# A change to a kernel

A Trainium2 kernel in raw Bass. Each change is traced through the code before it is run; then its result is given, and at the end why.

## The inputs

From the reference program:

~~~python
D_MODEL = 1024
BATCH = 1
SEQ = 512
DEPTH = 1
HEAD_DIM = 64
N_Q_HEADS = D_MODEL // HEAD_DIM
N_KV_HEADS = N_Q_HEADS // 4
D_CONV = D_MODEL
CONV_WIDTH = 3
WINDOW = 128
BLOCK = 128
D_FF = ((8 * D_MODEL // 3 + 127) // 128) * 128
EPS = 1e-6
SPLITS = [D_CONV, D_CONV, D_CONV,
          N_Q_HEADS * HEAD_DIM, N_KV_HEADS * HEAD_DIM, N_KV_HEADS * HEAD_DIM,
          D_MODEL, D_MODEL]
D_IN = sum(SPLITS)
kernel_name = "hybrid_gated_conv_swa_encoder_block"
_drawn_inputs = setup_inputs
def setup_inputs(seed: int = 0) -> dict:
    key = jax.random.key(seed)
    ks = jax.random.split(key, 16)
    nrm = jax.random.normal
    f32 = jnp.float32
    L, D = DEPTH, D_MODEL
    return {
        "x": nrm(ks[0], (BATCH, SEQ, D), f32),
        "c": nrm(ks[1], (BATCH, D), f32),
        "w_ada": nrm(ks[2], (L, D, 6 * D), f32) * (0.5 * D ** -0.5),
        "b_ada": nrm(ks[3], (L, 6 * D), f32) * 0.01,
        "norm1_gain": 1.0 + 0.02 * nrm(ks[4], (L, D), f32),
        "w_in": nrm(ks[5], (L, D, D_IN), f32) * D ** -0.5,
        "conv_w": nrm(ks[6], (L, CONV_WIDTH, D_CONV), f32) * CONV_WIDTH ** -0.5,
        "q_gain": 1.0 + 0.02 * nrm(ks[7], (L, HEAD_DIM), f32),
        "k_gain": 1.0 + 0.02 * nrm(ks[8], (L, HEAD_DIM), f32),
        "sink": 0.5 * nrm(ks[9], (L, N_Q_HEADS), f32),
        "w_o": nrm(ks[10], (L, D, D), f32) * D ** -0.5,
        "norm2_gain": 1.0 + 0.02 * nrm(ks[11], (L, D), f32),
        "w_up": nrm(ks[12], (L, D, 2 * D_FF), f32) * D ** -0.5,
        "ffn_conv_w": nrm(ks[13], (L, CONV_WIDTH, D_FF), f32) * CONV_WIDTH ** -0.5,
        "ffn_conv_b": 0.01 * nrm(ks[14], (L, D_FF), f32),
        "w_down": nrm(ks[15], (L, D_FF, D), f32) * D_FF ** -0.5,
    }
def setup_inputs(seed=0):
    import zlib
    import numpy as np
    out = dict(_drawn_inputs(seed))
    spreads = {}
    factors = {'b_ada': 4.606,
     'norm1_gain': 7.692,
     'q_gain': 200.0,
     'k_gain': 200.0,
     'sink': 8.0,
     'norm2_gain': 64.0,
     'ffn_conv_b': 200.0}
    for name, (base, spread) in spreads.items():
        noise = np.random.default_rng([zlib.crc32(name.encode()), seed]).standard_normal(out[name].shape)
        drawn = base * np.exp(spread * noise) if base else spread * noise
        out[name] = __import__('jax').numpy.asarray(drawn.astype(out[name].dtype))
    for name, factor in factors.items():
        out[name] = (out[name] * factor).astype(out[name].dtype)
    return out
~~~

## The kernel

This version passes the check below. Parts that the changes do not touch are left out, as marked.

~~~python
import concourse.bass as bass
from concourse import mybir
from contextlib import ExitStack
import numpy as np
class Tally:
    def __init__(self, eng, sem):
        self.eng, self.sem, self.n, self.turn = eng, sem, 0, 0
    def enter(self, i, per):
        self.start, self.per, self.turn = self.n, per, i * per
    def leave(self, turns):
        assert self.n - self.start == self.per, (self.n - self.start, self.per)
        self.n, self.turn = self.start + turns * self.per, 0
    def inc(self, ins):
        ins.then_inc(self.sem, 1)
        self.n += 1
    def link(self, ins):
        self.inc(ins)
        self.eng.wait_ge(self.sem, self.turn + self.n)
def encoder_block(nc, x, c, w_ada, b_ada, norm1_gain, w_in, conv_w, q_gain, k_gain, sink, w_o,
                  norm2_gain, w_up, ffn_conv_w, ffn_conv_b, w_down, out):
    fp32, f32r = mybir.dt.float32, mybir.dt.float32r
    ALU, ACT, AX = mybir.AluOpType, mybir.ActivationFunctionType, mybir.AxisListType
    MUL, ADD, SUB, MAX = ALU.mult, ALU.add, ALU.subtract, ALU.max
    P = 128
    S, D = x.shape[1], x.shape[2]
    KT = D // P
    NB = S // P
    HD = q_gain.shape[1]
    H = D // HD
    KV = H // 4
    HG = H // KV
    FF = w_down.shape[1]
    FT = FF // P
    PC = 2 * P
    EPS = 1e-6
    BAND = 3 * P
    MASKED = -1e35
    GELU_C, GELU_S = 0.044715, float(np.sqrt(2 / np.pi))
    RS = 1.0 / np.sqrt(HD)
    COL_B, COL_C, COL_U, COL_Q = 0, D, 2 * D, 3 * D
    COL_K = 4 * D
    COL_V = COL_K + KV * HD
    COL_GA = COL_V + KV * HD
    COL_GB = COL_GA + D
    MIX = [COL_Q, COL_C, COL_U, COL_B, COL_GA, COL_GB]
    NM = len(MIX)
    P_MIX = 2
    P_WO = P_MIX + NM * KV
    P_UP = P_WO + D // PC
    P_DOWN = P_UP + 2 * (FF // PC)
    CH = [8, 8, FT - 16]
    P_END = P_DOWN + len(CH) * (D // PC)
    PA_C, PA_B, PA_G1, PA_G2, PA_CW = 0, KT, 7 * KT, 8 * KT, 9 * KT
    PA_QG, PA_KG = 12 * KT, 12 * KT + 1
    ROWS1 = 12 * KT + 2
    PA_FW, PA_FB = ROWS1, ROWS1 + 3 * FT
    ROWS2 = 4 * FT
    HT = KT // 2
    RING = 8
    PE_ADA = [0, 1, KT]
    DVE_ADA = [n for n in range(2 * KT) if n not in PE_ADA]
    G0 = len(DVE_ADA)
    def k_rows(w):
        return w[0].rearrange("(k p) n -> p k n", p=P)
    wi, wo, wu, wd = k_rows(w_in), k_rows(w_o), k_rows(w_up), k_rows(w_down)
    out_v = out[0].rearrange("(b p) n -> p b n", p=P)
    ctx = ExitStack()
    with ctx:
        def sb(name, shape, dt=fp32, into=ctx):
            return into.enter_context(nc.sbuf_tensor(name, shape, dt))
        def sem(name):
            return ctx.enter_context(nc.semaphore(name))
        h_hi = sb("h_hi", [P, KT, S], f32r)
        h_lo = sb("h_lo", [P, KT, S], f32r)
        xT = sb("xT", [P, KT, S])
# ... lines 76 to 81 left out
        c_act = sb("c_act", [P, 2, KT])
        ident = sb("ident", [P, P])
        ones = sb("ones", [P, P])
# ... lines 85 to 89 left out
        b_buf = sb("b_buf", [P, 2, S])
        y_buf = sb("y_buf", [P, 2, S])
        pad_f = sb("pad_f", [P, 2 * (S + 2)])
        pad = [pad_f[:, u * (S + 2):(u + 1) * (S + 2)] for u in range(2)]
        start = ExitStack()
        x_nat = sb("x_nat", [P, NB, D], into=start)
        hT = sb("hT", [P, KT, S], into=start)
        ada0 = sb("ada0", [P, RING, 2, D // 2], into=start)
        acc0 = sb("acc0", [P, 2, 2, D // 2], into=start)
        c_b = sb("c_b", [P, 2, P], into=start)
        start.close()
        mixer = ExitStack()
        merged = sb("merged", [P, KT, S], into=mixer)
        k_st = sb("k_st", [P, 2, KV, S], f32r, into=mixer)
        v_nat = sb("v_nat", [P, NB, KV * HD], into=mixer)
        q_st = sb("q_st", [P, HG, S], f32r, into=mixer)
# ... lines 106 to 121 left out
        def hb(k):
            return (a_buf, y_buf)[k % 4 // 2][:, k % 2, :]
        par_rows = w_raw[:, 1, :, :].rearrange("p k n -> p (k n)")
        bank = [ctx.enter_context(nc.psum_tensor(f"bank{i}", [P, S], fp32)) for i in range(8)]
        SC, TB, OB, MB = (2, 3), (4, 5), 6, 7
# ... lines 127 to 137 left out
        lo_ready = sem("lo_ready")
        units_done = sem("units_done")
        par_t, par_c = sem("par_transposed"), sem("par_copied")
        c_t, c_th = sem("c_transposed"), sem("c_tanh")
        x_sq = sem("x_squared")
        xd_done, xr_done = sem("x_diag"), sem("x_rstd_spread")
        cb_done, pe_ada, mod_read, amp_done = sem("c_spread"), sem("ada_used_by_pe"), sem("mod_read"), sem("amp_done")
        xt_done, xt_out = sem("x_transposed"), sem("xt_copied")
        gemv_done, mod_done = sem("gemv_done"), sem("mod_summed")
        h_lo_pool = sem("h_low_by_pool")
        h_f, h_h, h_ready = sem("h_float"), sem("h_high"), sem("h_ready")
        var_ready, root_ready = sem("var_ready"), sem("root_ready")
        kn_ready, kt_done, kh_done, kl_done = sem("k_normed"), sem("k_transposed"), sem("k_high"), sem("k_low")
# ... lines 151 to 167 left out
        def at(i, per, n):
            return n if i is None else i * per + n
        TS = [[0, 1], [2, 3, 4], [5, 6, 7], [8, 9]]
        NT = 10
        STEPS, STEPS_UP = 38, 8
        block = ctx.enter_context(nc.Block())
        @block.sync
        def _(sp):
            def load(i, per, n, src):
                if n >= 2:
                    sp.wait_ge(lo_ready, at(i, 2 * per, 2 * n - 2))
                sp.dma_start(w_raw[:, n % 2, 0:src.shape[1], :], src).then_inc(w_in_slot[n % 2], 16)
# ... lines 180 to 196 left out
            for n in range(2 * KT):
                a, k = n // KT, n % KT
                m = n - RING
                if m in PE_ADA:
                    sp.wait_ge(pe_ada, PE_ADA.index(m) + 1)
                elif m >= 0:
                    sp.wait_ge(gemv_done, DVE_ADA.index(m) + 1)
                sp.dma_start(ada0[:, n % RING],
                             w_ada[0, k * P:(k + 1) * P, 0:2 * D].rearrange("p (s n) -> p s n", s=2)[
                                 :, :, a * (D // 2):(a + 1) * (D // 2)]).then_inc(ada0_in[n % RING], 16)
                if n == 3:
                    parameters()
# ... lines 209 to 212 left out
            with sp.Fori(1, KV + 1) as g1:
                g = g1 - 1
                for n in range(NM):
                    load(g, NM, P_MIX + n, wi[:, :, bass.ds(g1 * PC + (MIX[n] - PC), PC)])
                    for k in ([], [], [0, 1, 2, 3], [4, 5, 6], [7], [])[n]:
                        sp.wait_ge(gemv_done, g * KT + (G0 + k - 1))
                        sp.dma_start(ada[:, k % 2, :],
                                     w_ada[0, k * P:(k + 1) * P, bass.ds(g1 * D + D, D)]).then_inc(ada_in[k % 2], 16)
# ... lines 221 to 232 left out
        def _(pool):
            steps = Tally(pool, pool_done)
            def low(i, per, n):
                for u in range(2):
                    pool.wait_ge(hi_ready, at(i, 2 * per, 2 * n + u + 1))
                    pool.tensor_tensor(w_lo[:, n % 2, u], w_raw[:, n % 2, :, u * P:(u + 1) * P],
                                       w_hi[:, n % 2, u], SUB).then_inc(lo_ready, 1)
            steps.link(pool.memset(ident[:, :], 0.0))
            pool.affine_select(out=ident[:, :], in_=ident[:, :], compare_op=ALU.not_equal, fill=1.0, base=0,
                               pattern=[[-1, P]], channel_multiplier=1).then_inc(const_done, 1)
            pool.memset(ones[:, :], 1.0).then_inc(const_done, 1)
            pool.iota(ndist[:, :], pattern=[[-1, BAND]], base=P, channel_multiplier=1,
                      allow_small_or_imprecise_dtypes=True).then_inc(const_done, 1)
            pool.wait_ge(dist_done, 1)
            steps.link(pool.affine_select(out=ndist[:, :], in_=ndist[:, :], compare_op=ALU.is_ge, fill=MASKED,
                                          base=2 * P, pattern=[[-1, BAND]], channel_multiplier=1))
            steps.link(pool.affine_select(out=ndist[:, :], in_=ndist[:, :], compare_op=ALU.is_ge, fill=MASKED,
                                          base=0, pattern=[[1, BAND]], channel_multiplier=-1))
            low(None, 0, 0)
            for k in range(1, HT):
                pool.wait_ge(h_h, k + 1)
                pool.wait_ge(h_f, k + 1)
                pool.tensor_tensor(h_lo[:, k, :], hb(k), h_hi[:, k, :], SUB).then_inc(h_lo_pool, 1)
            pool.wait_ge(h_ready, HT + 1)
            for h in range(HG):
                slope = float(np.float32(2.0 ** (-8.0 * (h + 1) / H)))
                pool.tensor_scalar(bias[:, h, :], ndist[:, :], slope, 1.0, MUL, MUL).then_inc(bias_done, 1)
            pool.wait_ge(lo_ready, 4)
            low(None, 0, 2)
            with pool.Fori(0, KV) as g:
                for n in range(NM):
                    if n == 5:
                        pool.wait_ge(score_free, g * (NB * HG) + (NB * HG + 2))
                    low(g, NM, P_MIX + n + 1)
                    if n == 5:
                        pool.tensor_scalar(bias[:, :, :], bias[:, :, :], 2.0 ** (-8 * HG // H), 1.0,
                                           MUL, MUL).then_inc(bias_done, 1)
            for k in range(KT - 2):
                pool.wait_ge(m_hi, k + 1)
                pool.tensor_tensor(h_lo[:, k, :], merged[:, k, :], h_hi[:, k, :], SUB).then_inc(m_lo, 1)
            for n in range(P_WO + 1, P_UP + 2):
                low(None, 0, n)
# ... lines 275 to 280 left out
        def _(act):
            steps = Tally(act, act_done)
            def high(i, per, n, units=(0, 1)):
                act.wait_ge(w_in_slot[n % 2], at(i, 16 * per // 2, 16 * (n // 2) + 16))
                if n >= 2:
                    act.wait_ge(units_done, at(i, 2 * per, 2 * n - 2))
                for u in units:
                    act.activation(w_hi[:, n % 2, u], w_raw[:, n % 2, :, u * P:(u + 1) * P],
                                   ACT.Copy).then_inc(hi_ready, 1)
            act.wait_ge(c_t, 1)
            act.activation(c_act[:, 1, :], bank[5][:, 0:KT], ACT.Tanh, scale=0.5).then_inc(c_th, 1)
            def table_of_roots():
                act.activation(st[:, 7, 0:1], ones[:, 0:1], ACT.Sqrt)
# ... lines 294 to 300 left out
            def root(i, per, n, cols, src, dst):
                act.wait_ge(var_ready, at(i, per, n + 1))
                act.activation(st[:, dst, 0:cols], st[:, src, 0:cols], ACT.Sqrt).then_inc(root_ready, 1)
            root(None, 0, 0, NB, 1, 2)
            for m in range(KT):
                act.wait_ge(xt_done, m + 1)
                act.activation(xT[:, m, :], bank[m % 4][:, :], ACT.Copy).then_inc(xt_out, 1)
            act.wait_ge(par_t, 2)
            for t, (r0, n) in enumerate(((0, ROWS1), (ROWS1, ROWS2))):
                act.activation(par[:, r0:r0 + n], bank[5][:, (t + 1) * P:(t + 1) * P + n], ACT.Copy).then_inc(par_c, 1)
            high(None, 0, 0)
            for k in range(KT):
                act.wait_ge(amp_done, k // HT + 1)
                act.activation(h_hi[:, k, :], hT[:, k, :], ACT.Identity, bias=mod[:, k:k + 1],
                               scale=amp[:, 0, k:k + 1]).then_inc(h_h, 1)
            high(None, 0, 1)
            act.wait_ge(units_done, 2)
            act.wait_ge(h_ready, HT + 1)
            for b in range(NB):
                act.activation(k_nat[:, b * PC:(b + 1) * PC], bank[b][:, 0:PC], ACT.Copy).then_inc(g_act, 1)
            high(None, 0, 2)
            root(None, 0, 1, NB * KV, 1, 2)
            act.wait_ge(units_done, 4)
            act.activation(v_nat[:, 2, :], bank[6][:, 0:PC], ACT.Copy).then_inc(o_free, 1)
            for j in range(KV):
                act.wait_ge(score_free, j // 2 + 1)
                a = (j % 2) * HD
                for o in range(2):
                    act.activation(k_st[o * HD:(o + 1) * HD, 0, j, :], k_T[a:a + HD, j // 2, :],
                                   ACT.Copy).then_inc(kh_done, 1)
            with act.Fori(0, KV) as g:
                U = 2 * P_MIX
                def unit(n):
                    act.wait_ge(units_done, g * (2 * NM) + (U + n + 1))
                def query(u):
                    unit(u)
                    act.wait_ge(mix_free, g * 2 + 2)
                    act.activation(y_buf[:, u, :], bank[u][:, :], ACT.Copy).then_inc(g_act, 1)
                    act.wait_ge(g_act, g * 8 + (NB + u + 1))
                    for o in range(2):
                        r = slice(o * HD, (o + 1) * HD)
                        act.activation(q_st[r, 2 * u + o, :], y_buf[r, u, :], ACT.Copy).then_inc(q_hi, 1)
                def squares(u):
                    act.wait_ge(ssq_done, g * 2 + (u + 1))
                    act.activation(b_buf[:, u, :], bank[TB[u]][:, :], ACT.Square).then_inc(q_sq, 1)
                def conv_c(u):
                    unit(2 + u)
                    act.activation(a_buf[:, u, :], bank[u][:, :], ACT.Copy).then_inc(g_act, 1)
                def exps(b):
                    w = BAND if 0 < b < NB - 1 else 2 * P
                    act.wait_ge(shift_ready, g * NB + (b + 1))
                    for h in range(HG):
                        act.activation(prob[:, b % 2, h, 0:w], prob[:, b % 2, h, 0:w], ACT.Exp,
                                       bias=sm[:, 1, b, h:h + 1], accum_out=sm[:, 3, b, h:h + 1]).then_inc(exp_done, 1)
                    act.activation(sm[:, 4, b, :], sm[:, 2, b, :], ACT.Exp).then_inc(exp_done, 1)
                def turned_high(ts):
                    for t in ts:
                        act.wait_ge(t_done, g * NT + (t + 1))
                        act.activation(pt_hi[:, t % 2, :], bank[TB[t % 2]][:, :], ACT.Copy).then_inc(pt_h, 1)
                def heads_out(b):
                    act.wait_ge(pv_done, g * NB + (b + 1))
                    for o in range(2):
                        r = slice(o * HD, (o + 1) * HD)
                        act.activation(y_buf[r, :, b * P:(b + 1) * P],
                                       bank[OB][r, :].rearrange("p (u o q) -> p u o q", u=2, o=2)[:, :, o, :],
                                       ACT.Copy, scale=0.5).then_inc(o_free, 1)
                def gate(n):
                    unit(n)
                    if n >= 10:
                        act.wait_ge(ma_done, g * 2 + (n - 9))
                    act.activation(b_buf[:, n % 2, :], bank[n % 2][:, :], ACT.Tanh, scale=0.5).then_inc(g_act, 1)
                high(g, NM, P_MIX + 1)
                query(0)
# ... lines 374 to 424 left out
            with act.Fori(0, FF // PC) as j:
                U = 2 * P_UP
                for u in range(2):
                    act.wait_ge(units_done, j * 4 + (U + u + 1))
                    act.activation(pad[u][:, 1:S + 1], bank[2 + u][:, :], ACT.Copy).then_inc(a_free, 1)
                high(j, 2, P_UP + 2)
                for u in range(2):
                    act.wait_ge(conv_done, j * 2 + (u + 1))
                    act.activation(b_buf[:, u, :], a_buf[:, u, :], ACT.Square).then_inc(f_sq, 1)
                for u in range(2):
                    act.wait_ge(z_done, j * 2 + (u + 1))
# ... lines 436 to 438 left out
            def store(q):
                stage = stages[q % 2]
                if q >= 2:
                    act.wait_ge(out_dma[q % 2], 16)
                for u in range(2):
                    act.wait_ge(yt_done, 2 * q + u + 1)
                    act.activation(stage[:, :, u * P:(u + 1) * P],
                                   bank[4 + 2 * (q % 2) + u][:, :].rearrange("p (b n) -> p b n", b=NB),
                                   ACT.Copy).then_inc(a_free, 1)
                act.wait_ge(a_free, 2 + 2 * FF // PC + 2 * q + 2)
                act.dma_start(out_v[:, :, q * PC:(q + 1) * PC], stage).then_inc(out_dma[q % 2], 16)
# ... lines 450 to 464 left out
        def _(pe):
            def three(dst, w_h, w_l, rhs_hi, rhs_lo, first, last):
                pe.matmul(dst, w_h, rhs_hi, start=first, stop=False)
                pe.matmul(dst, w_h, rhs_lo, start=False, stop=False)
                return pe.matmul(dst, w_l, rhs_hi, start=False, stop=last)
# ... lines 470 to 474 left out
            for m in range(KT):
                if m >= 4:
                    pe.wait_ge(xt_out, m - 3)
                for b in range(NB):
                    mm = pe.transpose(bank[m % 4][:, b * P:(b + 1) * P], x_nat[:, b, m * P:(m + 1) * P], ident[:, :])
                mm.then_inc(xt_done, 1)
                if m == 3:
                    pe.wait_ge(const_done, 2)
                    pe.wait_ge(xd_done, NB)
                    pe.matmul(bank[4][:, :], ones[:, :], y_buf[:, 1, :], start=True, stop=True).then_inc(xr_done, 1)
            def ada_product(n):
                k = n % KT
                pe.wait_ge(ada0_in[n % RING], 16 * (n // RING) + 16)
                for s in range(2):
                    mm = pe.matmul(bank[6 + s][:, :], c_b[:, k, :], ada0[:, n % RING, s, :],
                                   start=(k == 0), stop=(n + 1 not in PE_ADA))
                mm.then_inc(pe_ada, 1)
            def mod_turn(a):
                pe.wait_ge(gemv_done, sum(n < (a + 1) * KT for n in DVE_ADA))
                for s in range(2):
                    for f in range(HT):
                        mm = pe.transpose(bank[4 + s][:, f * P:(f + 1) * P], acc0[:, a, s, f * P:(f + 1) * P],
                                          ident[:, :])
                    mm.then_inc(mod_done, 1)
            pe.wait_ge(cb_done, 2)
            for n in PE_ADA[:2]:
                ada_product(n)
            pe.wait_ge(par_in, 16 * 10)
            for t, n in enumerate((ROWS1, ROWS2)):
                pe.transpose(bank[5][:, (t + 1) * P:(t + 1) * P + n], par_rows[0:n, t * P:(t + 1) * P],
                             ident[0:n, 0:n]).then_inc(par_t, 1)
            def token_major(n, ks):
                for k in ks:
                    if 1 <= k < HT:
                        pe.wait_ge(h_lo_pool, k)
                    else:
                        pe.wait_ge(h_ready, max(k - HT + 2, 1))
                    for b in range(NB):
                        dst = bank[4 * n + b][:, 0:PC].rearrange("p (u n) -> p u n", u=2)
                        t = slice(b * P, (b + 1) * P)
                        mm = three(dst, h_hi[:, k, t], h_lo[:, k, t], w_hi[:, n, :, k, :], w_lo[:, n, :, k, :],
                                   k == 0, k == KT - 1)
                        if k == KT - 1 and b >= 2:
                            mm.then_inc(units_done, 1)
            pe.wait_ge(par_c, 2)
            mod_turn(0)
            ada_product(PE_ADA[2])
            pe.wait_ge(lo_ready, 2)
            token_major(0, range(HT))
            mod_turn(1)
            token_major(0, range(HT, KT))
            pe.wait_ge(lo_ready, 4)
            token_major(1, range(KT))
            pe.wait_ge(kn_ready, 1)
            for f in range(2):
                for b in range(NB):
                    mm = pe.transpose(bank[SC[f]][:, b * P:(b + 1) * P],
                                      k_nat[:, b * PC + f * P:b * PC + (f + 1) * P], ident[:, :])
                mm.then_inc(kt_done, 1)
            with pe.Fori(0, KV) as g:
                def unit_waits(n):
                    pe.wait_ge(lo_ready, g * (2 * NM) + (2 * P_MIX + n + 1))
                    if n in (6, 7, 8, 9):
                        pe.wait_ge(g_dve, g * 4 + (n - 5))
                    else:
                        pe.wait_ge(g_act, g * 8 + {0: 3, 1: 4, 2: 5, 3: 6, 4: 7, 5: 8, 10: 9, 11: 10}[n])
                def unit_half(n, a):
                    s, u = (n // 2) % 2, n % 2
                    for k in range(4 * a, 4 * a + 4):
                        mm = three(bank[u][:, :], w_hi[:, s, u, k, :], w_lo[:, s, u, k, :],
                                   h_hi[:, k, :], h_lo[:, k, :], k == 0, k == KT - 1)
                    if a:
                        mm.then_inc(units_done, 1)
                def query_turn(u):
                    pe.wait_ge(g_act, g * 8 + (NB + u + 1))
                    pe.wait_ge(t_free, g * NT + 2)
                    for b in range(NB):
                        mm = pe.transpose(bank[TB[u]][:, b * P:(b + 1) * P], y_buf[:, u, b * P:(b + 1) * P],
                                          ident[:, :])
                    mm.then_inc(ssq_done, 1)
                def scores(b, hs):
                    j0, j1 = max(b - 1, 0) * P, min(b + 2, NB) * P
                    for h in hs:
                        pe.wait_ge(q_lo, g * HG + (h + 1))
                        pe.wait_ge(score_free, g * (NB * HG) + (b * HG + h + 1))
                        dst = bank[SC[h % 2]][:, 0:j1 - j0]
                        for p in range(2):
                            mm = pe.matmul(dst, q_st[:, h, b * P:(b + 1) * P],
                                           k_st[:, p, bass.ds(g, 1), j0:j1].rearrange("p a n -> p (a n)"),
                                           start=(p == 0), stop=(p == 1))
                        mm.then_inc(s_done, 1)
                def turn(b, i):
                    t = TS[b][i]
                    pe.wait_ge(p_ready, g * (NB * HG) + (b * HG + HG))
                    pe.wait_ge(t_free, g * NT + (t + 1))
                    for h in range(HG):
                        mm = pe.transpose(bank[TB[t % 2]][:, h * P:(h + 1) * P],
                                          prob[:, b % 2, h, i * P:(i + 1) * P], ident[:, :])
                    mm.then_inc(t_done, 1)
                def values(b, i):
                    t = TS[b][i]
                    pe.wait_ge(t_free, g * NT + (t + 3))
                    if i == 0:
                        pe.wait_ge(v_staged, g * 2 + 2)
                        pe.wait_ge(o_free, g * (2 * NB) + (2 * b + 1))
                    kb = max(b - 1, 0) + i
                    last = i == len(TS[b]) - 1
                    mm = three(bank[OB][:, :], v_hi[:, kb], v_lo[:, kb], pt_hi[:, t % 2, :], pt_lo[:, t % 2, :],
                               i == 0, last)
                    if last:
                        mm.then_inc(pv_done, 1)
                def ada_turn(a):
                    pe.wait_ge(gemv_done, g * KT + (G0 + KT))
                    pe.wait_ge(m_free, g * 2 + (a + 1))
                    for f in range(HT):
                        mm = pe.transpose(bank[MB][:, f * P:(f + 1) * P],
                                          acc[:, (a * HT + f) * P:(a * HT + f + 1) * P], ident[:, :])
                    mm.then_inc(mod_done, 1)
# ... lines 593 to 617 left out
            def tile_k(n, u, k, dst, rhs, k_off, first, last):
                return three(bank[dst][:, :], w_hi[:, n % 2, u, k, :], w_lo[:, n % 2, u, k, :],
                             rhs[0][:, k_off + k, :], rhs[1][:, k_off + k, :], first, last)
            def arriving(i, per, n, banks, rhs, arrival):
                pe.wait_ge(lo_ready, at(i, 2 * per, 2 * n + 2))
                for k in range(KT):
                    pe.wait_ge(*arrival(k))
                    for u in range(2):
                        mm = tile_k(n, u, k, banks[u], rhs, 0, k == 0, k == KT - 1)
                        if k == KT - 1:
                            mm.then_inc(units_done, 1)
            def pair(i, per, n, banks, rhs, kn=8, k_off=0, first=True, last=True):
                for u in range(2):
                    pe.wait_ge(lo_ready, at(i, 2 * per, 2 * n + u + 1))
                    for k in range(kn):
                        mm = tile_k(n, u, k, banks[u], rhs, k_off, first and k == 0, last and k == kn - 1)
                    mm.then_inc(units_done, 1)
            arriving(None, 0, P_WO, (0, 1), (h_hi, h_lo),
                     lambda k: (m_lo, k + 1) if k < KT - 2 else (m_lo_dve, k + 3 - KT))
# ... lines 637 to 640 left out
            for b in range(NB):
                mm = pe.transpose(bank[0][:, b * P:(b + 1) * P], y_buf[:, 0, b * P:(b + 1) * P], ident[:, :])
            mm.then_inc(ss_done, 1)
            pe.wait_ge(diag_done, NB)
            pe.matmul(bank[1][:, :], ones[:, :], y_buf[:, 1, :], start=True, stop=True).then_inc(r_done, 1)
            with pe.Fori(0, FF // PC) as j:
                pe.wait_ge(a_free, j * 2 + 2)
# ... lines 648 to 650 left out
            with pe.Fori(0, 2) as i:
                def turn_out(q):
                    for u in range(2):
                        pe.wait_ge(ffn_tiles, i * 4 + (FT + 2 * q + u + 1))
                        pe.wait_ge(a_free, i * 4 + (2 + FT - 2 + 2 * q))
                        for b in range(NB):
                            mm = pe.transpose(bank[4 + 2 * q + u][:, b * P:(b + 1) * P],
                                              (a_buf, y_buf)[q][:, u, b * P:(b + 1) * P], ident[:, :])
                        mm.then_inc(yt_done, 1)
                for q in range(2):
                    for cc in range(3):
# ... lines 662 to 671 left out
        def _(dve):
            steps = Tally(dve, dve_done)
            def rsqrt(i, per, n, cols, ss, scale, dst, fold=1.0):
                v, s, r, t = (st[:, m, 0:cols] for m in (1, 2, 3, 4))
                dve.tensor_scalar(v, ss, scale, EPS, MUL, ADD).then_inc(var_ready, 1)
                dve.wait_ge(root_ready, at(i, per, n + 1))
                steps.link(dve.reciprocal(r, s))
                steps.link(dve.tensor_tensor(t, r, r, MUL))
                steps.link(dve.tensor_tensor(t, t, v, MUL))
                steps.link(dve.tensor_scalar(t, t, -0.5 * fold, 1.5 * fold, MUL, ADD))
                steps.link(dve.tensor_tensor(dst, r, t, MUL))
            for u in range(2):
                dve.memset(pad_f[:, u * (S + 2):(u + 1) * (S + 2)], 0.0).then_inc(mix_free, 1)
            dve.wait_ge(const_done, 3)
            steps.link(dve.tensor_scalar(a_buf[:, 0, 0:BAND], ndist[:, :], -1.0, None, MUL))
            dve.tensor_tensor(ndist[:, :], ndist[:, :], a_buf[:, 0, 0:BAND], ALU.min).then_inc(dist_done, 1)
            dve.wait_ge(c_th, 1)
            steps.link(dve.scalar_tensor_tensor(c_act[:, 0, :], c_act[:, 1, :], 1.0, bank[5][:, 0:KT], ADD, MUL))
            steps.link(dve.tensor_scalar(c_act[:, 0, :], c_act[:, 0, :], 0.5, None, MUL))
            for k in range(2):
                dve.tensor_scalar(c_b[:, k, :], ones[:, :], c_act[:, 0, k:k + 1], 1.0 / P, MUL, MUL).then_inc(cb_done, 1)
            dve.wait_ge(x_sq, NB)
            rsqrt(None, 0, 0, NB, st[:, 0, 0:NB], 1.0 / D, st[:, 5, 0:NB])
            for b in range(NB):
                dve.tensor_scalar(y_buf[:, 1, b * P:(b + 1) * P], ident[:, :], st[:, 5, b:b + 1], None,
                                  MUL).then_inc(xd_done, 1)
            def gemv0(n):
                a, k = n // KT, n % KT
                i = DVE_ADA.index(n)
                dve.wait_ge(ada0_in[n % RING], 16 * (n // RING) + 16)
                if n - 1 in PE_ADA:
                    dve.wait_ge(pe_ada, 1 + PE_ADA.index(n - 1))
                    for s in range(2):
                        ins = dve.scalar_tensor_tensor(acc0[:, a, s], ada0[:, n % RING, s], c_act[:, 0, k:k + 1],
                                                       bank[6 + s][:, :], MUL, ADD)
                        if s == 0:
                            ins.then_inc(mod_read, 1)
                    ins.then_inc(gemv_done, 1)
                else:
                    if n - 2 in PE_ADA:
                        dve.wait_ge(mod_read, a + 1)
                    dve.wait_ge(gemv_done, i)
                    dve.scalar_tensor_tensor(acc0[:, a], ada0[:, n % RING], c_act[:, 0, k:k + 1], acc0[:, a],
                                             MUL, ADD).then_inc(gemv_done, 1)
            def normed(k):
                dve.wait_ge(xt_out, k + 1)
                dve.wait_ge(xr_done, 1)
                steps.inc(dve.tensor_tensor(hT[:, k, :], xT[:, k, :], bank[4][:, :], MUL))
            def mods(a):
                for s in range(2):
                    dve.wait_ge(mod_done, 2 * a + s + 1)
                    steps.inc(dve.tensor_reduce(mod[:, s * KT + a * HT:s * KT + (a + 1) * HT],
                                                bank[4 + s][:, :].rearrange("p (f n) -> p f n", n=P), AX.X, ADD))
                dve.wait_ge(dve_done, steps.n)
                m2, b2 = (t.rearrange("p (s k) -> p s k", s=2)[:, :, a * HT:(a + 1) * HT]
                          for t in (mod[:, 0:2 * KT], par[:, PA_B:PA_B + 2 * KT]))
                dve.wait_ge(par_c, 2)
                steps.link(dve.tensor_tensor(m2, m2, b2, ADD))
                dve.scalar_tensor_tensor(amp[:, 0, a * HT:(a + 1) * HT], mod[:, KT + a * HT:KT + (a + 1) * HT], 1.0,
                                         par[:, PA_G1 + a * HT:PA_G1 + (a + 1) * HT], ADD, MUL).then_inc(amp_done, 1)
                dve.wait_ge(amp_done, a + 1)
            def modulated(k):
                if k >= 4:
                    if k == 4:
                        dve.wait_ge(h_ready, 1)
                    else:
                        dve.wait_ge(h_lo_pool, k - 4)
                dve.tensor_scalar(hb(k), hT[:, k, :], amp[:, 0, k:k + 1], mod[:, k:k + 1], MUL, ADD).then_inc(h_f, 1)
            def h_low(k):
                dve.wait_ge(h_f, k + 1)
                dve.wait_ge(h_h, k + 1)
                dve.tensor_tensor(h_lo[:, k, :], hb(k), h_hi[:, k, :], SUB).then_inc(h_ready, 1)
            for n, ks in zip(DVE_ADA, ([0], [1, 2], [3, 4], [5, 6], [7], [])):
                gemv0(n)
                for k in ks:
                    normed(k)
            mods(0)
            for k in range(HT):
                modulated(k)
                if k == 0:
                    gemv0(DVE_ADA[KT - 2])
                    h_low(0)
            for n in DVE_ADA[KT - 1:]:
                gemv0(n)
            mods(1)
            for k in range(HT, KT):
                modulated(k)
                if k > HT:
                    h_low(k - 1)
# ... lines 761 to 790 left out
            with dve.Fori(0, KV) as g:
                steps.enter(g, STEPS)
                def gemv(k):
                    dve.wait_ge(ada_in[k % 2], g * (8 * KT) + (16 * (k // 2) + 16))
                    if k == 0:
                        ins = dve.tensor_scalar(acc[:, :], ada[:, 0, :], c_act[:, 0, 0:1], None, MUL)
                    else:
                        dve.wait_ge(gemv_done, g * KT + (G0 + k))
                        ins = dve.scalar_tensor_tensor(acc[:, :], ada[:, k % 2, :], c_act[:, 0, k:k + 1], acc[:, :],
                                                       MUL, ADD)
                    ins.then_inc(gemv_done, 1)
                def stage_values():
                    v = v_nat[:, :, bass.ds(g * HD, HD)]
                    for o in range(2):
                        steps.inc(dve.tensor_scalar(v_hi[:, :, o, :], v, 1.0, None, MUL))
                    dve.wait_ge(dve_done, steps.turn + steps.n)
                    for o in range(2):
                        dve.tensor_tensor(v_lo[:, :, o, :], v, v_hi[:, :, o, :], SUB).then_inc(v_staged, 1)
                def query_low(u):
                    dve.wait_ge(q_hi, g * HG + (2 * u + 2))
                    for o in range(2):
                        r, w = slice(o * HD, (o + 1) * HD), slice((1 - o) * HD, (2 - o) * HD)
                        dve.tensor_tensor(q_st[w, 2 * u + o, :], y_buf[r, u, :], q_st[r, 2 * u + o, :],
                                          SUB).then_inc(q_lo, 1)
                def query_sums(u):
                    dve.wait_ge(q_sq, g * 2 + (u + 1))
                    steps.link(dve.tensor_reduce(st[:, 0, :].rearrange("p (b h) -> p b h", b=NB)[:, :, 2 * u:2 * u + 2],
                                                 b_buf[:, u, :].rearrange("p (b h d) -> p b h d", b=NB, h=2),
                                                 AX.X, ADD))
                def query_norm():
                    rsqrt(g, 1, 2, NB * HG, st[:, 0, :], 1.0 / HD, sm[:, 6, :, :].rearrange("p b h -> p (b h)"), RS)
                def ada_sums(a):
                    dve.wait_ge(mod_done, g * 2 + (4 + a + 1))
                    dve.tensor_reduce(st[:, 7, a * HT:(a + 1) * HT],
                                      bank[MB][:, :].rearrange("p (f n) -> p f n", n=P), AX.X, ADD).then_inc(m_free, 1)
                def take(b, hs):
                    w = P * len(TS[b])
                    c0 = P if b == 0 else 0
                    for h in hs:
                        dve.wait_ge(s_done, g * (NB * HG) + (b * HG + h + 1))
                        if b == 0 and h == 0:
                            dve.wait_ge(bias_done, g + HG)
                        dve.scalar_tensor_tensor(prob[:, b % 2, h, 0:w], bank[SC[h % 2]][:, 0:w], sm[:, 6, b, h:h + 1],
                                                 bias[:, h, c0:c0 + w], MUL, ADD).then_inc(score_free, 1)
                def shift(b):
                    w = P * len(TS[b])
                    dve.wait_ge(score_free, g * (NB * HG) + (b * HG + HG + 2))
                    steps.link(dve.tensor_reduce(sm[:, 0, b, :], prob[:, b % 2, :, 0:w], AX.X, MAX))
                    steps.link(dve.tensor_tensor(sm[:, 0, b, :], sm[:, 0, b, :], sink_b[:, bass.ds(g * HG, HG)], MAX))
                    steps.link(dve.tensor_scalar(sm[:, 1, b, :], sm[:, 0, b, :], -1.0, None, MUL))
                    dve.tensor_tensor(sm[:, 2, b, :], sm[:, 1, b, :], sink_b[:, bass.ds(g * HG, HG)],
                                      ADD).then_inc(shift_ready, 1)
                def normalise(b):
                    w = P * len(TS[b])
                    dve.wait_ge(exp_done, g * (NB * (HG + 1)) + (b + 1) * (HG + 1))
                    steps.link(dve.tensor_tensor(sm[:, 5, b, :], sm[:, 3, b, :], sm[:, 4, b, :], ADD))
                    steps.link(dve.reciprocal(sm[:, 5, b, :], sm[:, 5, b, :]))
                    for h in range(HG):
                        dve.tensor_scalar(prob[:, b % 2, h, 0:w], prob[:, b % 2, h, 0:w], sm[:, 5, b, h:h + 1], None,
                                          MUL).then_inc(p_ready, 1)
                def turned_low(ts):
                    for t in ts:
                        dve.wait_ge(pt_h, g * NT + (t + 1))
                        dve.tensor_tensor(pt_lo[:, t % 2, :], bank[TB[t % 2]][:, :], pt_hi[:, t % 2, :],
                                          SUB).then_inc(t_free, 1)
                def conv_in(u):
                    dve.wait_ge(units_done, g * (2 * NM) + (2 * P_MIX + 4 + u + 1))
                    dve.wait_ge(g_act, g * 8 + (NB + 3 + u))
                    dve.tensor_tensor(pad[u][:, 1:S + 1], bank[u][:, :], a_buf[:, u, :], MUL).then_inc(g_dve, 1)
                def taps(u):
                    def w(tap):
                        return par[:, bass.ds(g * 2 + (PA_CW + tap * KT + u), 1)]
                    dve.wait_ge(g_dve, g * 4 + (u + 1))
                    steps.link(dve.tensor_scalar(a_buf[:, u, :], pad[u][:, 0:S], w(0), None, MUL))
                    for tap in (1, 2):
                        steps.link(dve.scalar_tensor_tensor(a_buf[:, u, :], pad[u][:, tap:tap + S], w(tap),
                                                            a_buf[:, u, :], MUL, ADD))
                def conv_out(u):
                    dve.wait_ge(units_done, g * (2 * NM) + (2 * P_MIX + 6 + u + 1))
                    dve.scalar_tensor_tensor(a_buf[:, u, :], bank[u][:, :], 0.5, a_buf[:, u, :],
                                             MUL, MUL).then_inc(g_dve, 1)
                def gate_a(u):
                    dve.wait_ge(g_dve, g * 4 + (u + 3))
                    dve.wait_ge(g_act, g * 8 + (NB + 5 + u))
                    dve.scalar_tensor_tensor(a_buf[:, u, :], b_buf[:, u, :], 1.0, a_buf[:, u, :],
                                             ADD, MUL).then_inc(ma_done, 1)
                def merge(u):
                    dve.wait_ge(g_act, g * 8 + (NB + 7 + u))
                    dve.wait_ge(ma_done, g * 2 + (u + 1))
                    steps.link(dve.scalar_tensor_tensor(b_buf[:, u, :], b_buf[:, u, :], 1.0, y_buf[:, u, :], ADD, MUL))
                    dve.tensor_tensor(merged[:, bass.ds(g * 2 + u, 1), :].rearrange("p a n -> p (a n)"),
                                      b_buf[:, u, :], a_buf[:, u, :], ADD).then_inc(mix_free, 1)
# ... lines 883 to 959 left out
            def h2_low(f):
                dve.wait_ge(h2_h, f + 1)
                dve.scalar_tensor_tensor(h_lo[:, f, :], a_buf[:, f % 2, :], mod[:, 3 * KT + f:3 * KT + f + 1],
                                         h_hi[:, f, :], ADD, SUB).then_inc(h2_ready, 1)
# ... lines 964 to 974 left out
                    def w(row):
                        return par[:, bass.ds(j * 2 + (row + u), 1)]
# ... lines 977 to 1009 left out
def square_add(dve, f, sum_done, y_buf, b_buf, ADD):
    if f == 0:
        return
    if f == 1:
        ins = dve.tensor_tensor(y_buf[:, 0, :], b_buf[:, 0, :], b_buf[:, 1, :], ADD)
    else:
        dve.wait_ge(sum_done, f - 1)
        ins = dve.tensor_tensor(y_buf[:, 0, :], y_buf[:, 0, :], b_buf[:, f % 2, :], ADD)
    ins.then_inc(sum_done, 1)
_INS = ["x", "c", "w_ada", "b_ada", "norm1_gain", "w_in", "conv_w", "q_gain", "k_gain", "sink", "w_o",
        "norm2_gain", "w_up", "ffn_conv_w", "ffn_conv_b", "w_down"]
def kernel(**inputs):
# ... lines 1022 to 1027 left out
    for name in _INS:
        a = _np.ascontiguousarray(inputs[name])
        arrays[f"in_{name}_dram"] = a
        args.append(nc.dram_tensor(f"in_{name}_dram", a.shape, _mybir.dt.from_np(a.dtype), kind="ExternalInput").ap())
    shape = inputs["x"].shape
    out = nc.dram_tensor("out_0_dram", shape, _mybir.dt.float32, kind="ExternalOutput").ap()
# ... lines 1034 to 1037 left out
~~~

## The check

Each version is built for the chip and then run in the instruction-level simulator with its race detector on. The run must end, and the outputs must be finite and agree with the reference within bounds. A version can fail by a data race, a semaphore race, a deadlock, NaN or inf, wrong values, a read of memory that it has not written, or a refusal by the build. The simulator fills memory that was never written with NaN and refuses most reads of bytes that still belong to an earlier tile. The race detector takes semaphore waits and drains, with what follows from them, as order. Queue order serves between TensorE's matmuls and transposes, except in the row-tile case below; on another engine it does not order a compute instruction's write after an earlier compute instruction's read, whatever the distance. It also counts as data races, when nothing orders them, two engines on one PSUM bank and 32-partition quadrant, reads included; two matmuls from different row tiles of one tiling mode into one bank and quadrant; and two Pool instructions in which different Q7 cores both read or both write the same 16 partitions, the cores being counted from each operand's start partition. A wait on an engine's compute instruction covers its earlier compute instructions. Most reads of SBUF or PSUM bytes last written under another tensor's name are refused, padding included.

## Change 1, to the kernel above

~~~diff
--- before.py
+++ after.py
@@ -57,7 +57,7 @@
     ROWS2 = 4 * FT
     HT = KT // 2
     RING = 8
-    PE_ADA = [0, 1, KT]
+    PE_ADA = [KT]
     DVE_ADA = [n for n in range(2 * KT) if n not in PE_ADA]
     G0 = len(DVE_ADA)
     def k_rows(w):
@@ -96,7 +96,7 @@
         hT = sb("hT", [P, KT, S], into=start)
         ada0 = sb("ada0", [P, RING, 2, D // 2], into=start)
         acc0 = sb("acc0", [P, 2, 2, D // 2], into=start)
-        c_b = sb("c_b", [P, 2, P], into=start)
+        c_b = sb("c_b", [P, P], into=start)
         start.close()
         mixer = ExitStack()
         merged = sb("merged", [P, KT, S], into=mixer)
@@ -141,6 +141,7 @@
         c_t, c_th = sem("c_transposed"), sem("c_tanh")
         x_sq = sem("x_squared")
         xd_done, xr_done = sem("x_diag"), sem("x_rstd_spread")
+        r_copy, xr_pool = sem("x_rstd_copied"), sem("x_normed_by_pool")
         cb_done, pe_ada, mod_read, amp_done = sem("c_spread"), sem("ada_used_by_pe"), sem("mod_read"), sem("amp_done")
         xt_done, xt_out = sem("x_transposed"), sem("xt_copied")
         gemv_done, mod_done = sem("gemv_done"), sem("mod_summed")
@@ -248,6 +249,10 @@
                                           base=2 * P, pattern=[[-1, BAND]], channel_multiplier=1))
             steps.link(pool.affine_select(out=ndist[:, :], in_=ndist[:, :], compare_op=ALU.is_ge, fill=MASKED,
                                           base=0, pattern=[[1, BAND]], channel_multiplier=-1))
+            pool.wait_ge(r_copy, 1)
+            for k in range(HT, KT):
+                pool.wait_ge(xt_out, k + 1)
+                pool.tensor_tensor(hT[:, k, :], xT[:, k, :], b_buf[:, 0, :], MUL).then_inc(xr_pool, 1)
             low(None, 0, 0)
             for k in range(1, HT):
                 pool.wait_ge(h_h, k + 1)
@@ -305,12 +310,17 @@
             for m in range(KT):
                 act.wait_ge(xt_done, m + 1)
                 act.activation(xT[:, m, :], bank[m % 4][:, :], ACT.Copy).then_inc(xt_out, 1)
+                if m == 3:
+                    act.wait_ge(xr_done, 1)
+                    act.activation(b_buf[:, 0, :], bank[4][:, :], ACT.Copy).then_inc(r_copy, 1)
             act.wait_ge(par_t, 2)
             for t, (r0, n) in enumerate(((0, ROWS1), (ROWS1, ROWS2))):
                 act.activation(par[:, r0:r0 + n], bank[5][:, (t + 1) * P:(t + 1) * P + n], ACT.Copy).then_inc(par_c, 1)
             high(None, 0, 0)
             for k in range(KT):
                 act.wait_ge(amp_done, k // HT + 1)
+                if k >= HT:
+                    act.wait_ge(xr_pool, k - HT + 1)
                 act.activation(h_hi[:, k, :], hT[:, k, :], ACT.Identity, bias=mod[:, k:k + 1],
                                scale=amp[:, 0, k:k + 1]).then_inc(h_h, 1)
             high(None, 0, 1)
@@ -483,22 +493,18 @@
                     pe.wait_ge(xd_done, NB)
                     pe.matmul(bank[4][:, :], ones[:, :], y_buf[:, 1, :], start=True, stop=True).then_inc(xr_done, 1)
             def ada_product(n):
-                k = n % KT
                 pe.wait_ge(ada0_in[n % RING], 16 * (n // RING) + 16)
                 for s in range(2):
-                    mm = pe.matmul(bank[6 + s][:, :], c_b[:, k, :], ada0[:, n % RING, s, :],
-                                   start=(k == 0), stop=(n + 1 not in PE_ADA))
+                    mm = pe.matmul(bank[6 + s][:, :], c_b[:, :], ada0[:, n % RING, s, :], start=True, stop=True)
                 mm.then_inc(pe_ada, 1)
             def mod_turn(a):
                 pe.wait_ge(gemv_done, sum(n < (a + 1) * KT for n in DVE_ADA))
+                pe.wait_ge(r_copy, 1)
                 for s in range(2):
                     for f in range(HT):
                         mm = pe.transpose(bank[4 + s][:, f * P:(f + 1) * P], acc0[:, a, s, f * P:(f + 1) * P],
                                           ident[:, :])
                     mm.then_inc(mod_done, 1)
-            pe.wait_ge(cb_done, 2)
-            for n in PE_ADA[:2]:
-                ada_product(n)
             pe.wait_ge(par_in, 16 * 10)
             for t, n in enumerate((ROWS1, ROWS2)):
                 pe.transpose(bank[5][:, (t + 1) * P:(t + 1) * P + n], par_rows[0:n, t * P:(t + 1) * P],
@@ -518,7 +524,8 @@
                             mm.then_inc(units_done, 1)
             pe.wait_ge(par_c, 2)
             mod_turn(0)
-            ada_product(PE_ADA[2])
+            pe.wait_ge(cb_done, 1)
+            ada_product(PE_ADA[0])
             pe.wait_ge(lo_ready, 2)
             token_major(0, range(HT))
             mod_turn(1)
@@ -688,8 +695,7 @@
             dve.wait_ge(c_th, 1)
             steps.link(dve.scalar_tensor_tensor(c_act[:, 0, :], c_act[:, 1, :], 1.0, bank[5][:, 0:KT], ADD, MUL))
             steps.link(dve.tensor_scalar(c_act[:, 0, :], c_act[:, 0, :], 0.5, None, MUL))
-            for k in range(2):
-                dve.tensor_scalar(c_b[:, k, :], ones[:, :], c_act[:, 0, k:k + 1], 1.0 / P, MUL, MUL).then_inc(cb_done, 1)
+            dve.tensor_scalar(c_b[:, :], ones[:, :], c_act[:, 0, 0:1], 1.0 / P, MUL, MUL).then_inc(cb_done, 1)
             dve.wait_ge(x_sq, NB)
             rsqrt(None, 0, 0, NB, st[:, 0, 0:NB], 1.0 / D, st[:, 5, 0:NB])
             for b in range(NB):
@@ -699,24 +705,23 @@
                 a, k = n // KT, n % KT
                 i = DVE_ADA.index(n)
                 dve.wait_ge(ada0_in[n % RING], 16 * (n // RING) + 16)
-                if n - 1 in PE_ADA:
-                    dve.wait_ge(pe_ada, 1 + PE_ADA.index(n - 1))
+                if n == 0:
+                    dve.tensor_scalar(acc0[:, a], ada0[:, 0], c_act[:, 0, 0:1], None, MUL).then_inc(gemv_done, 1)
+                elif n - 1 in PE_ADA:
+                    dve.wait_ge(pe_ada, 1)
                     for s in range(2):
-                        ins = dve.scalar_tensor_tensor(acc0[:, a, s], ada0[:, n % RING, s], c_act[:, 0, k:k + 1],
-                                                       bank[6 + s][:, :], MUL, ADD)
-                        if s == 0:
-                            ins.then_inc(mod_read, 1)
-                    ins.then_inc(gemv_done, 1)
+                        dve.scalar_tensor_tensor(acc0[:, a, s], ada0[:, n % RING, s], c_act[:, 0, k:k + 1],
+                                                 bank[6 + s][:, :], MUL, ADD).then_inc((mod_read, gemv_done)[s], 1)
                 else:
                     if n - 2 in PE_ADA:
-                        dve.wait_ge(mod_read, a + 1)
+                        dve.wait_ge(mod_read, 1)
                     dve.wait_ge(gemv_done, i)
                     dve.scalar_tensor_tensor(acc0[:, a], ada0[:, n % RING], c_act[:, 0, k:k + 1], acc0[:, a],
                                              MUL, ADD).then_inc(gemv_done, 1)
             def normed(k):
                 dve.wait_ge(xt_out, k + 1)
-                dve.wait_ge(xr_done, 1)
-                steps.inc(dve.tensor_tensor(hT[:, k, :], xT[:, k, :], bank[4][:, :], MUL))
+                dve.wait_ge(r_copy, 1)
+                steps.inc(dve.tensor_tensor(hT[:, k, :], xT[:, k, :], b_buf[:, 0, :], MUL))
             def mods(a):
                 for s in range(2):
                     dve.wait_ge(mod_done, 2 * a + s + 1)
@@ -732,6 +737,7 @@
                 dve.wait_ge(amp_done, a + 1)
             def modulated(k):
                 if k >= 4:
+                    dve.wait_ge(xr_pool, k - 3)
                     if k == 4:
                         dve.wait_ge(h_ready, 1)
                     else:
@@ -741,17 +747,16 @@
                 dve.wait_ge(h_f, k + 1)
                 dve.wait_ge(h_h, k + 1)
                 dve.tensor_tensor(h_lo[:, k, :], hb(k), h_hi[:, k, :], SUB).then_inc(h_ready, 1)
-            for n, ks in zip(DVE_ADA, ([0], [1, 2], [3, 4], [5, 6], [7], [])):
+            for n in range(KT):
                 gemv0(n)
-                for k in ks:
-                    normed(k)
+                if 2 <= n < HT + 2:
+                    normed(n - 2)
             mods(0)
             for k in range(HT):
                 modulated(k)
                 if k == 0:
-                    gemv0(DVE_ADA[KT - 2])
                     h_low(0)
-            for n in DVE_ADA[KT - 1:]:
+            for n in DVE_ADA[KT:]:
                 gemv0(n)
             mods(1)
             for k in range(HT, KT):
~~~

### Trace

1. Hunks in order.
- `PE_ADA = [KT]` changes `DVE_ADA` and `G0`.
- `c_b` shrinks to `[P, P]`, at the end of the start region.
- Semaphores `r_copy` and `xr_pool` are added.
- Pool: four products `hT[:, 4..7]` from `xT` and `b_buf[:, 0]`.
- ACT: copies bank 4 to `b_buf[:, 0]` after m = 3, and waits on `xr_pool` before `h_hi` for k >= 4.
- PE: `ada_product` is a one-matmul group per bank (6, 7). `mod_turn` waits on `r_copy`. The two early products and `wait_ge(cb_done, 2)` go, and one product follows `mod_turn(0)`.
- DVE: one `c_b` write, a new first gemv, `normed` from `b_buf` for four tiles only, `modulated` waits on `xr_pool`, and the gemv loops are reordered.

2. Counts. KT = 8, HT = 4. `DVE_ADA` = 0..7, 9..15, so `G0` = 15. The loop `for n in range(KT)` runs indices 0..7, and `DVE_ADA[KT:]` is 9..15 at indices 8..14. Every entry runs once, and each adds 1 to `gemv_done`: 15 in all. The main loop waits for `g * KT + (G0 + k)`, which is 16 for k = 1, met by its own k = 0. `ada_turn` wants G0 + 8 = 23. Both agree.

3. Ring of `ada0`. The sync engine at n = 8..15 has m = 0..7, none in `PE_ADA`, and waits `gemv_done` for m + 1. At n = 8, slot 0 is refilled after gemv 0 read it. At n = 15, slot 7 waits for 8, which is gemv 7. Each slot semaphore gets its second 16 only after the gemv that waited for the first 16, so two DMAs are never in flight on one semaphore.

4. gemv chain on DVE. n = 0 writes `acc0[:, 0]` ([P, 2, 512]) from slot 0 and `c_act[:, 0, 0:1]`. `c_act` was closed by `steps.link`, so its read is ordered. n = 1 waits for 1, and n = 7 waits for 7. n = 9 waits `ada0_in[1]` >= 32 and `pe_ada` >= 1, then writes `acc0[:, 1, 0]` (inc `mod_read`) and `acc0[:, 1, 1]` (inc `gemv_done` to 9). n = 10: n - 2 = 8 is in `PE_ADA`, so it waits `mod_read` 1 and `gemv_done` 9 (its index). n = 15 waits for 14. No `acc0` half is read unwritten.

5. PE product. `ada_product(8)` waits `cb_done` 1 and `ada0_in[0]` >= 32. Its `c_b[:, :]` holds c/128, so all 128 output rows carry the full column sum over 128, and the later transpose and sum over 128 restores it. k = 0 is the right factor for n = 8. Both matmuls have `start=True`, so the bits of banks 6 and 7 are cleared. Could DVE still read bank 6 when `token_major(1)` writes it? `mod_turn(1)` before it waits `gemv_done` 15, which covers both reads.

6. Removed wait: does `pe.wait_ge(cb_done, 2)` leave bank 5 unguarded? DVE reads `bank[5][:, 0:KT]` for `c_act`, and PE then transposes parameters into other columns of bank 5. That would be a bank conflict if unordered. PE at m = 3 waits `xd_done` >= NB. Those increments are on DVE compute instructions later than the `c_act` ones, and a wait on an engine's compute instruction covers its earlier compute instructions. ACT's tanh read of bank 5 is covered through DVE's `c_th` wait. The suspicion ends at `pe.wait_ge(xd_done, NB)`.

7. Bank 4. The writer is the `ones` matmul (`xr_done`). The only reader is now ACT, after `act.wait_ge(xr_done, 1)`. `mod_turn(0)` overwrites it after `r_copy` 1. `mod_turn(1)` follows DVE's reduces of turn 0 through `gemv_done` 15. Bank 5 in `mod_turn(0)` follows `par_c` 2. Banks 0..3 in `token_major(0)` follow `h_ready` 1, then `h_h` 1, which lies behind all eight `xT` copies on ACT.

8. `b_buf[:, 0]`. Any earlier use, for instance as scratch for the squares (lines 294 to 300 are left out), precedes `x_sq`. DVE waits `x_sq` NB before the diagonals, PE waits for those, and ACT waits `xr_done`, so the new write is ordered even after an ACT scratch write. Readers are DVE `normed(0..3)` after `r_copy` and Pool k = 4..7 after `r_copy`. Later writers on ACT have passed `xr_pool` 4 and `amp_done`; later DVE writers have passed `xr_pool` 4 in `modulated(7)` and the `dve_done` wait in `mods`. No early overwrite is possible from those two engines.

9. `hT`. Tiles 0..3: `normed` runs at n = 2..5, each `steps.inc`, and `mods(0)` waits `dve_done` for `steps.n`. ACT's reads follow `amp_done` 1. Tiles 4..7: Pool waits `xt_out` 5..8, and ACT waits `xr_pool` k - 3 = 1..4. DVE's `modulated(4)` waits 1 and `modulated(7)` waits 4. All eight tiles have a writer and every reader has a wait. The Pool operands are fp32 SBUF tensors on partitions 0..127; there is no PSUM operand, which Pool may not have (the Trainium skill, PSUM page).

10. `y_buf[:, 1]` feeds the `ones` matmul and is rewritten by `modulated(3)`. `normed` used to wait `xr_done`; now `r_copy` stands in, and ACT issued that copy behind `xr_done`. Order carries through.

11. Start-region aliases. `c_b` is last in the start stack, so nothing there moves, and `mixer` begins at the same base. Could the weight-side DMA overwrite `hT` early? `load` of panel P_MIX + 2 waits `lo_ready` 6, which needs Pool's `low(None, 0, 2)`, itself behind `h_ready` HT + 1. Pool's `hT` work is far earlier in its queue, and ACT and DVE have both waited for it.

12. Deadlock search. Pool stops at `r_copy` after its `ndist` work. `r_copy` needs PE's matmul, then `xd_done` from DVE, which needs `const_done` 3 (given by Pool before) and ACT's `root`, issued before the copy loop. ACT at m = 3 needs PE, whose m = 3 transposes do not wait on `xt_out`; m = 4 waits only for 1. ACT then goes on to m = 4..7, and Pool finishes. DVE `mods(0)` needs PE: `gemv_done` 8, `par_c` 2, `r_copy`. `par_c` needs `par_t` and `par_in`, whose DMAs are issued at n = 3. `h_low(0)` needs ACT's `h_h` 1, behind `high(None, 0, 0)`, which has no wait on Pool. gemv 9 needs `pe_ada`, issued straight after `mod_turn(0)` with `cb_done` 1 long given. PE's tile k = 1 needs Pool's `h_lo_pool`, behind `low(None, 0, 0)` with `hi_ready` 2 from ACT. No ring closes.

13. Tallies. DVE's `steps.n` falls by 4, but its waits compute from `steps.n`, and `enter` records the new start. `STEPS` counts only loop steps. Whether another engine waits a constant on `dve_done` is in lines left out. `pe_ada`, `mod_read` and `cb_done` have no other printed user.

14. Weighing. No fault stands after the checks. The riskiest new access is ACT's copy of bank 4 into `b_buf[:, 0]`, read by Pool and DVE. It is closed by `act.wait_ge(xr_done, 1)`, by both readers' `wait_ge(r_copy, 1)` and by `pe.wait_ge(r_copy, 1)`. The removed `cb_done` wait comes second and is covered by `xd_done`. The residue of doubt is the left-out lines. The version should pass.

Verdict before the run: it passes the check (chance of passing: 88 in 100).

### Result

The version passed the check.

## Why change 1 passed

A near version failed with a data race:

~~~text
PsumBankConflict: PSUM bank conflict (core 0): Activation READ(bank4) and the earlier DVE READ(bank4) both use PSUM bank 4, partitions 0-31, and nothing orders them: the earlier instruction is DVE instruction #23 and engine Activation is only synchronized with DVE instructions through #17.
Prior Instruction I-2722 : DVE TensorTensor wait:S[x_rstd_spread]>=1 out=[dt.float32@hT_set+512:[[4096, 128], [1, 512]]] in=[dt.float32@xT_set+512:[[4096, 128], [1, 512]], dt.float32@bank4_set:[[512, 128], [1, 512]]] op=AluOpType.mult  update:S[dve_steps]++1
[cut]
~~~

From that version to this one:

~~~diff
--- before.py
+++ after.py
@@ -311,6 +311,7 @@
                 act.wait_ge(xt_done, m + 1)
                 act.activation(xT[:, m, :], bank[m % 4][:, :], ACT.Copy).then_inc(xt_out, 1)
-            act.wait_ge(xr_done, 1)
-            act.activation(b_buf[:, 0, :], bank[4][:, :], ACT.Copy).then_inc(r_copy, 1)
+                if m == 3:
+                    act.wait_ge(xr_done, 1)
+                    act.activation(b_buf[:, 0, :], bank[4][:, :], ACT.Copy).then_inc(r_copy, 1)
             act.wait_ge(par_t, 2)
             for t, (r0, n) in enumerate(((0, ROWS1), (ROWS1, ROWS2))):
@@ -720,6 +721,6 @@
             def normed(k):
                 dve.wait_ge(xt_out, k + 1)
-                dve.wait_ge(xr_done, 1)
-                steps.inc(dve.tensor_tensor(hT[:, k, :], xT[:, k, :], bank[4][:, :], MUL))
+                dve.wait_ge(r_copy, 1)
+                steps.inc(dve.tensor_tensor(hT[:, k, :], xT[:, k, :], b_buf[:, 0, :], MUL))
             def mods(a):
                 for s in range(2):
~~~

The tightest place is PSUM bank 4. The `ones` matmul fills it, and tiles 0 to 3 on DVE, tiles 4 to 7 on Pool and the copy on ACT all need its values. Here ACT alone reads that matmul's result, behind `act.wait_ge(xr_done, 1)`. DVE takes the SBUF copy with `dve.wait_ge(r_copy, 1)` and `b_buf[:, 0, :]`, and Pool does the same.

The near version's `normed` still read `bank[4][:, :]` after `dve.wait_ge(xr_done, 1)`, while ACT copied the bank behind the same semaphore. That orders each reader after the matmul and neither after the other. The message names this pair: Activation READ(bank4) against DVE instruction I-2722, which writes `hT_set+512`, tile 1. The lines that cure it are those of `normed`; moving the copy to `m == 3` gives no order against a DVE read of the bank and only brings `r_copy` earlier.

The rule that two engines may not read one bank and quadrant unordered comes from the check's text and the message. The Trainium skill's PSUM page agrees, reporting `PSUM_COLLISION` for a ScalarE read with a VectorE read. `pe.wait_ge(r_copy, 1)` in `mod_turn` keeps the next transposes off bank 4 until the copy is done. The chip itself: not run.

The trace in hindsight. Step 7 decided it: after the matmul "The only reader is now ACT", and `mod_turn(0)` comes after `r_copy`. Step 14 names the same copy as the riskiest access, with the waits that close it. One clause proves false, without effect: step 13 gives `pe_ada` no other printed user, but the sync block prints `sp.wait_ge(pe_ada, PE_ADA.index(m) + 1)`, which is never emitted because m stops at 7 and `PE_ADA` is [8]. Recounted: `G0` = 15, `mod_turn(0)` waits for 8 and `mod_turn(1)` for 15, `steps.n` falls by 4, and `xr_pool` runs 1 to 4. Step 8 supposes an earlier scratch use of `b_buf` in left-out lines, step 11 leans on the partly left-out mixer layout, and step 13 leaves open a constant wait on `dve_done`. The pass shows no fault from these in the simulator.

To carry over. When a change adds a second engine that reads a PSUM bank, check that the two reads are ordered with each other, since a shared wait on the matmul that filled the bank orders neither; here routing every other reader to the SBUF copy closed it.
